# A change to a kernel

A Trainium2 kernel in raw Bass. Each change is traced through the code before it is run; then its result is given, and at the end why.

## The inputs

From the reference program:

~~~python
D_MODEL = 1024
BATCH = 1
SEQ = 512
DEPTH = 1
GRID_W = 64
CTX_LEN = 256
FNET_DIM = 512
FNET_GROUPS = 4
FNET_GROUP_DIM = FNET_DIM // FNET_GROUPS
HG_DIM = 512
HG_HEADS = 4
HG_HEAD_DIM = HG_DIM // HG_HEADS
HG_CHUNK = 16
D_FF = 2816
CONV_K = 3
N_MOD = 6
EPS = 1e-6
OFF_FNET = 0
OFF_Q = OFF_FNET + FNET_DIM
OFF_FF = OFF_Q + HG_DIM
OFF_FB = OFF_FF + HG_DIM
OFF_I = OFF_FB + HG_DIM
OFF_G = OFF_I + HG_DIM
OFF_GA = OFF_G + HG_DIM
OFF_GB = OFF_GA + D_MODEL
IN_DIM = OFF_GB + D_MODEL
DEPTH_2 = 2
N_MIXERS = 2
RET_HEADS = 4
RET_QK_DIM = D_MODEL // RET_HEADS
RET_V_DIM = 2 * D_MODEL // RET_HEADS
RET_CHUNK = 128
DECAY_EXP_FWD = 5.0
DECAY_EXP_BWD = 5.5
ROPE_BASE = 10000.0
CONV_WIDTH = 3
FFN_HIDDEN = -(-8 * D_MODEL // (3 * 256)) * 256
N_RET_LAYERS = (DEPTH_2 + N_MIXERS - 1) // N_MIXERS
N_CONV_LAYERS = DEPTH_2 // N_MIXERS
_drawn_inputs = setup_inputs
def setup_inputs(seed=0):
    out = dict(first_inputs(seed))
    for name, value in second_inputs(seed + 1).items():
        if name != "x":
            out[name + "_2"] = value
    return out
def setup_inputs(seed=0):
    import zlib
    import numpy as np
    out = dict(_drawn_inputs(seed))
    spreads = {}
    factors = {'ctx': 8.0,
     'c_ctx': 8.0,
     'hg_lb': 8.0,
     'hg_onorm_g': 4.394,
     'ffn_conv_b': 8.0,
     'norm_mix_2': 3.888,
     'norm_ffn_2': 6.544,
     'final_norm_2': 2.698}
    for name, (base, spread) in spreads.items():
        noise = np.random.default_rng([zlib.crc32(name.encode()), seed]).standard_normal(out[name].shape)
        drawn = base * np.exp(spread * noise) if base else spread * noise
        out[name] = jnp.asarray(drawn.astype(out[name].dtype))
    for name, factor in factors.items():
        out[name] = (out[name] * factor).astype(out[name].dtype)
    return out
~~~

## The kernel

This version passes the check below. Parts that the changes do not touch are left out, as marked.

~~~python
from contextlib import ExitStack
import numpy as np
import concourse.bass as bass
from concourse import mybir
F32 = mybir.dt.float32
F32R = mybir.dt.float32r
I32 = mybir.dt.int32
ALU = mybir.AluOpType
ACT = mybir.ActivationFunctionType
P = 128
D = 1024
KT = D // P
L, LC = 512, 256
LT, LCT = L // P, LC // P
GRID = 64
ROWS = L // GRID
FF = 2816
# ... lines 18 to 24 stand in the diff
RAW = 2
AHEAD = RING - 1
B_GATES = 0
B_VAL = B_GATES + 8
# ... lines 29 to 36 stand in the diff
B_SW0 = B_RET + 16 * HEADS
B_SD0 = B_SW0 + 2 * HT
B_CIN = B_SD0 + HT
B_COUT = B_CIN + 24
# ... lines 41 to 43 left out
COLS = {}
# ... lines 45 to 52 left out
DEC_W = L + (LT - 1) * P
DEC_N = DEC_W + LCT * L
ROW_C2, ROW_C, ROW_CTX2 = range(3)
FOLDED = [(0, 0, 0, 1), (0, 1, 0, 1), (1, 0, 1, 1), (1, 1, 1, 1),
# ... lines 57 to 62 stand in the diff
    def plus(self, n):
        return Block(self.at + n, self.i, self.per)
    def count(self, n=0):
        return self.at + n if self.i is None else self.i * self.per + (self.at + n)
    def loads(self):
        first = 16 * (self.at // RAW + 1)
        return first if self.i is None else self.i * (16 * self.per // RAW) + first
def program(nc, wstream, ada_kn, ada_nk, x_in, ctx1_in, ctx2_in, cols_in, crow_in, ident_in, masks_in,
            dft1_in, dft2_in, rope_in, dec_in, out):
    with ExitStack() as ctx:
        def sem(name):
            return ctx.enter_context(nc.semaphore(name))
# ... lines 75 to 81 left out
        def sb(name, shape, dt=F32, at=None):
            nbytes = 4 * int(np.prod(shape[1:]))
            return nc.alloc_sbuf_tensor_at(name, shape, dt, offset=region(nbytes) if at is None else at)
# ... lines 85 to 88 left out
        KB = 1024
        r_hx = region(32 * KB)
        hx_hi = sb("hx_hi", [P, KT, L], F32R, r_hx)
        hx_lo = sb("hx_lo", [P, KT, L], F32R, r_hx + 16 * KB)
# ... lines 93 to 99 left out
        ident = sb("ident", [P, P])
# ... lines 101 to 108 left out
        ada = sb("ada", [P, 128])
# ... lines 110 to 115 left out
        r_scr = region(12 * KB)
        r_hc = region(16 * KB)
# ... lines 118 to 125 left out
        for n, at in ((1, r_arena + 72 * KB), (2, r_hx + 16 * KB)):
# ... lines 127 to 136 left out
        r_q, r_k, r_f, r_x, r_v = (r_arena + 16 * KB * n for n in range(5))
        hq = sb("hq", [P, LT, 2, HEADS, P], F32, r_q)
        hk = sb("hk", [P, LT, 2, HEADS, P], F32, r_k)
# ... lines 140 to 151 left out
        kd_x = [sb(f"kd_x{s}", [P, HEADS, P], F32, r_scr + (4 + 2 * s) * KB) for s in range(2)]
# ... lines 153 to 157 left out
        ho = sb("ho", [P, LT, 2, HEADS, P], F32, r_f)
        yb_hi = sb("yb_hi", [P, HEADS, L], F32R, r_q)
        yb_lo = sb("yb_lo", [P, HEADS, L], F32R, r_q + 8 * KB)
# ... lines 161 to 173 stand in the diff
        hid_hi = sb("hid_hi", [P, HT, L], F32R, r_hc)
        hid_lo = sb("hid_lo", [P, HT, L], F32R, r_hc + 44 * KB)
        sgate = [sb(f"sgate{s}", [P, L], F32, r_hc + (88 + 2 * s) * KB) for s in range(2)]
        hidden = [sb(f"hidden{s}", [P, L], F32, r_hc + (92 + 2 * s) * KB) for s in range(2)]
        zpad = [[sb(f"zpad{s}{k}", [P, ROWS + 2, GRID + 2], F32, r_scr + 2656 * (2 * s + k)) for k in range(2)]
# ... lines 179 to 205 left out
        bank = [ctx.enter_context(nc.psum_tensor(f"bank{n}", [P, L], F32)) for n in range(8)]
        bx, by = bank[0:2], bank[2:4]
# ... lines 208 to 212 left out
        hi_ready, lo_ready, block_done = sem("hi_ready"), sem("lo_ready"), sem("block_done")
        x_free, y_free = sem("x_free"), sem("y_free")
        ada_in = [sem(f"ada_in{s}") for s in range(2)]
        ada_done = sem("ada_done")
        ada_cols = sem("ada_cols")
        x_landed, ctx_landed = sem("x_landed"), sem("ctx_landed")
        cols_landed, crow_landed, ident_landed = sem("cols_landed"), sem("crow_landed"), sem("ident_landed")
        dft1_landed, dft2_landed, masks_landed = sem("dft1_landed"), sem("dft2_landed"), sem("masks_landed")
# ... lines 221 to 227 left out
        f_ready, k_ready, v_ready = sem("f_ready"), sem("k_ready"), sem("v_ready")
        kc_level, kc_turned, kd_ready, s0_mm, s_ready = (
            sem("kc_level"), sem("kc_turned"), sem("kd_ready"), sem("s0_mm"), sem("s_ready"))
        gs_ready = sem("gs_ready")
        level_ready, level_mm, chunk_ready = sem("level_ready"), sem("level_mm"), sem("chunk_ready")
        k_gathered = sem("k_gathered")
        k_turned, kd_copied, upd_mm, upd_done = sem("k_turned"), sem("kd_copied"), sem("upd_mm"), sem("upd_done")
        o_mm, o_ready, osq_ready, osum_mm, ostd, orstd, on_ready, yb_f, yb_h, yb_l = (
            sem("o_mm"), sem("o_ready"), sem("osq_ready"), sem("osum_mm"), sem("ostd"), sem("orstd"),
            sem("on_ready"), sem("yb_f"), sem("yb_h"), sem("yb_l"))
        folded = sem("folded")
        pq_mm, pq_ready, ya_mm, ya_f, ya_h, ya_l = (
            sem("pq_mm"), sem("pq_ready"), sem("ya_mm"), sem("ya_f"), sem("ya_h"), sem("ya_l"))
        m_f, m_h, m_l = sem("m_f"), sem("m_h"), sem("m_l")
# ... lines 242 to 266 left out
        n1x, n2, nmx, nffn0, nmix1, nffn1, nf2 = (Norm(shared, (sq, std, std, rstd), n, n) for n in range(7))
        n1c, nmc = (Norm(norm_sems(f"norm_c{n + 1}"), (c_sq[n], c_std[n], c_std[n], c_rstd[n])) for n in range(2))
        nf1 = Norm(norm_sems("norm_f"), (f_sq, f_std, f_root, f_rstd))
        def split_hi(act, b):
            nb = b.plus(AHEAD)
            if nb.at >= N_BLOCKS:
                return
            act.wait_ge(raw_ready[nb.at % RAW], nb.loads())
            if nb.at >= RING:
                act.wait_ge(block_done, nb.count(1 - RING))
            nc.scalar.activation(w_hi[nb.at % RING][:], w_raw[nb.at % RAW][:], ACT.Copy).then_inc(hi_ready, 1)
        def split_lo(dve, b):
            nb = b.plus(AHEAD)
            if nb.at >= N_BLOCKS:
                return
            dve.wait_ge(hi_ready, nb.count(1))
            nc.vector.tensor_tensor(w_lo[nb.at % RING][:], w_raw[nb.at % RAW][:],
                                    w_hi[nb.at % RING][:].bitcast(F32), ALU.subtract).then_inc(lo_ready, 1)
        def ada_load(act, a, i=None, per=0):
            n = a if i is None else i * per + a
            if a >= 2:
                act.wait_ge(ada_done, n - 1)
            src = ada_nk[a] if i is None else ada_nk[bass.ds(n, 1)].rearrange("o p n -> (o p) n")
            act.dma_start(ada_raw[a % 2][:], src).then_inc(ada_in[a % 2], 16)
        def ada_reduce(dve, a, row, i=None, per=0, row_c=None):
            landed = 16 * (a // 2 + 1)
            dve.wait_ge(ada_in[a % 2], landed if i is None else i * (16 * per // 2) + landed)
            n = a if i is None else i * per + a
            w = ada_raw[a % 2]
            if row_c is not None:
                nc.vector.tensor_tensor_reduce(crow[:, ROW_C, :], w[:], crow[:, row_c, :], 1.0, 0.0, ALU.mult, ALU.add,
                                               ada_sum[:, 4 + a % 4:5 + a % 4])
            nc.vector.tensor_tensor_reduce(w[:], w[:], crow[:, row, :], 1.0, 0.0, ALU.mult, ALU.add,
                                           ada_sum[:, a % 4:a % 4 + 1]).then_inc(ada_done, 1)
            dve.wait_ge(ada_done, n + 1)
            bias = COLS["ada_b"] + 16 + a
            if row_c is not None:
                nc.vector.tensor_tensor(ada_c[:, a - 32:a - 31], ada_sum[:, 4 + a % 4:5 + a % 4],
                                        cols[:, bias:bias + 1], ALU.add)
            if i is None:
                dst, bcol = ada[:, a:a + 1], cols[:, bias:bias + 1]
            else:
                dst, bcol = ada[:, bass.ds(n, 1)], cols[:, bass.ds(n + (COLS["ada_b"] + 16), 1)]
            nc.vector.tensor_tensor(dst, ada_sum[:, a % 4:a % 4 + 1], bcol, ALU.add).then_inc(ada_cols, 1)
        def three(out_ap, terms, first, last):
            n = 3 * len(terms)
            at = 0
            for sh, sl, mh, ml in terms:
                for s, m in ((sh, mh), (sh, ml), (sl, mh)):
                    ins = nc.tensor.matmul(out_ap, s, m, start=first and at == 0, stop=last and at == n - 1)
                    at += 1
            return ins
        def wtile(b, t):
            s = b.at % RING
            return w_hi[s][:, t * P:(t + 1) * P], w_lo[s][:, t * P:(t + 1) * P]
# ... lines 322 to 324 left out
        def square(act, nm, j, src, n=L, scale=None):
# ... lines 326 to 329 left out
        def add_square(dve, nm, j, n=L):
# ... lines 331 to 342 left out
        def norm_root(act, nm, n, src_bank, eps=eps_col):
# ... lines 344 to 350 left out
        def norm_rec(dve, nm, n=L):
# ... lines 352 to 376 left out
        def col(name, j, n=1):
            return cols[:, COLS[name] + j:COLS[name] + j + n]
# ... lines 379 to 409 left out
        UPDATES = [(0, 0), (LT - 1, 1), (1, 0), (LT - 2, 1), (2, 0), (LT - 3, 1)]
        JX = {"turn": 0, "gates": 8, "q": 16, "merge": 28, "up": 44, "turn2": 88, "ret": 96, "sw0": 96 + 10 * HEADS - 2}
# ... lines 412 to 414 left out
        JY = {"turn": 0, "gates": 8, "merge": 16, "out": 32, "down": 40, "ret": 48,
              "sw0": 48 + 16 * HEADS}
# ... lines 417 to 422 left out
        def before(base_count, i, per):
            return base_count if i is None else i * per + base_count
# ... lines 425 to 445 left out
        def take_x(pe, job, i=None, per=0):
            if job >= 2:
                pe.wait_ge(x_free, before(job - 1, i, per))
            return bx[job % 2]
        def take_y(pe, job, i=None, per=0):
            if job >= 2:
                pe.wait_ge(y_free, before(job - 1, i, per))
            return by[job % 2]
# ... lines 454 to 506 left out
        def pair_pe(pe, nm, pair, ends=True):
# ... lines 508 to 516 left out
        def block_pe(pe, b, dst):
            pe.wait_ge(lo_ready, b.count(1))
            for k in range(KT):
                wh, wl = wtile(b, k)
                ins = three(dst[:], [(wh, wl, hx_hi[:, k, :], hx_lo[:, k, :])], k == 0, k == KT - 1)
            ins.then_inc(block_done, 1)
# ... lines 523 to 561 left out
        def _(pe):
# ... lines 563 to 596 left out
            for n in range(2, 8):
# ... lines 598 to 600 left out
                for k in range(KT):
                    wh, wl = wtile(b, k)
# ... lines 603 to 624 left out
            for d in range(2):
                for h in range(HEADS):
                    for t in range(LCT):
                        ins = nc.tensor.matmul(bank[4 + d][:, h * P:(h + 1) * P], kd_c[:, d, h, t, :],
# ... lines 629 to 634 stand in the diff
                    for c in (c0, c0 + 1):
                        pe.wait_ge(level_ready, level_step(c0, r, c) + 1)
                        if r >= 1:
                            pe.wait_ge(k_gathered, level_step(c0, r, c) - 2 * (c0 // 2) - 1)
                        for h in range(HEADS):
                            dst = bw[c % 2][:, h * P:(h + 1) * P]
                            if r == 0:
                                ins = nc.tensor.matmul(dst, ksum[c % 2][:, h, :], hq[:, c, 0, h, :],
                                                       start=True, stop=True)
                            else:
# ... lines 645 to 668 stand in the diff
                for h in range(HEADS):
# ... lines 670 to 675 stand in the diff
                    pe.wait_ge(osq_ready, c - 1)
                for h in range(HEADS):
                    dst = bw[c % 2][:, h * P:(h + 1) * P]
                    nc.tensor.matmul(dst, v_x[:, c, h * P:(h + 1) * P], att[c][:, h, :], start=True, stop=False)
# ... lines 680 to 687 left out
            def pq_pe(t):
                for gp in range(2):
                    n = 2 * t + gp
                    if n >= 2:
                        pe.wait_ge(pq_ready, n - 1)
# ... lines 693 to 695 left out
                    ins.then_inc(pq_mm, 1)
            pe.wait_ge(dft1_landed, 16)
            pe.wait_ge(folded, 6)
            for c in range(3):
# ... lines 700 to 711 stand in the diff
            for g in range(HEADS):
                if g >= 2:
                    pe.wait_ge(ya_l, g - 1)
                for n, (t, cs, at, width) in enumerate(FOLDED):
                    ins = nc.tensor.matmul(bw[g % 2][:, at * P:(at + width) * P], pq[:, t, g, cs * P:(cs + 1) * P],
# ... lines 717 to 742 stand in the diff
                return Block(B_UP + u, i, 4), take_x(pe, JX["up"] + u, i, 4)
            pair_pe(pe, n2, [up_job(None, u) for u in range(2)])
            for u in (2, 3):
                block_pe(pe, *up_job(None, u))
# ... lines 747 to 749 left out
            def context_pe(job):
                if job == 0:
                    pe.wait_ge(ctx2_landed, 16)
                if job < 4:
                    for j in (2 * job, 2 * job + 1):
                        dst = take_x(pe, JX["turn2"] + j)
# ... lines 756 to 764 left out
            def wo_pe(b0, jy, i, ready):
                for n in range(4):
                    b = Block(b0 + n, i, 16)
                    pe.wait_ge(lo_ready, b.count(1))
                    for u in range(2):
                        dst = take_y(pe, jy + 2 * n + u, i, 16)
# ... lines 771 to 882 left out
        def swiglu_act(act, w, first_block, jx, jy, ada0_at):
            with act.Fori(0, HT // 2) as i:
                for u in range(2):
# ... lines 886 to 889 left out
                    act.wait_ge(block_done, b.count(1))
                    act.wait_ge(lo_ready, b.count(AHEAD - 1))
                    nc.scalar.activation(sw[u][:], bx[(jx + u) % 2][:], ACT.Silu).then_inc(x_free, 1)
                    split_hi(act, b.plus(1))
                    if ada0_at is not None:
                        ada_load(act, ada0_at + 2 * u + 2, i, 4)
# ... lines 896 to 905 stand in the diff
        def down_act(act, first_block, job0, norms, ada_of, beside):
            ends = [tiles[-1][0].at - first_block for _, tiles in down_jobs(first_block)]
            for n in range(HT + 1):
# ... lines 909 to 911 left out
                for j in range(KT):
                    if ends[j] == n - 1:
                        act.wait_ge(y_free, job0 + j + 1)
# ... lines 915 to 917 left out
        def osqrt(act, c):
            act.wait_ge(osum_mm, c + 1)
            if c >= 1:
                act.wait_ge(orstd, c)
            nc.scalar.activation(std[:], bn[:], ACT.Sqrt, scale=1.0 / P, bias=eps_col[:]).then_inc(ostd, 1)
        @block.scalar
        def _(act):
# ... lines 925 to 958 left out
            for n in range(8):
# ... lines 960 to 966 left out
                nc.scalar.activation(sig[n % 2][:, :L], bx[n % 2][:], ACT.Sigmoid).then_inc(x_free, 1)
                nc.scalar.activation(sig[n % 2][:, L:], by[n % 2][:, :LC], ACT.Sigmoid).then_inc(y_free, 1)
                act.wait_ge(x_free, JX["gates"] + n + 1)
                nc.scalar.activation(hf[:, :, 1 - d, h, :], sig[n % 2][:, :L].rearrange("p (c t) -> p c t", c=LT),
                                     ACT.Identity, scale=oml[:, h:h + 1], bias=lb[:, h:h + 1]).then_inc(f_ready, 1)
                act.wait_ge(y_free, JY["gates"] + n + 1)
                nc.scalar.activation(fc[:, 1 - d, h, :], sig[n % 2][:, L:], ACT.Identity, scale=oml[:, h:h + 1],
# ... lines 974 to 979 stand in the diff
                nc.scalar.activation(dst, six[t][:], ACT.Copy).then_inc(v_ready, 1)
# ... lines 981 to 986 stand in the diff
                ins.then_inc(x_free, 1)
            for g in range(4):
                act.wait_ge(kc_turned, g + 1)
                nc.scalar.activation(kd_c[:, g // 2, 2 * (g % 2):2 * (g % 2) + 2, :, :].rearrange("p h t n -> p (h t n)"),
                                     bw[g % 2][:], ACT.Copy).then_inc(kd_ready, 1)
            for d in range(2):
# ... lines 993 to 1005 stand in the diff
                            if r >= 2:
                                act.wait_ge(level_mm, n - 1)
# ... lines 1008 to 1072 stand in the diff
            def conv_in(i, s, at):
                for k in range(2):
                    b = Block(B_UP + 2 * (at + s) + k, i, 4)
                    split_hi(act, b)
                    act.wait_ge(block_done, b.count(1))
# ... lines 1078 to 1081 left out
                    src = bx[k][:].rearrange("p (r c) -> p r c", r=ROWS)
                    nc.scalar.activation(zpad[s][k][:, 1:ROWS + 1, 1:GRID + 1], src, ACT.Copy)
                    nc.scalar.activation(acc[s][k][:], bx[k][:], ACT.Identity, scale=centre, bias=bias).then_inc(x_free, 1)
            def conv_out(i, s, at):
# ... lines 1086 to 1090 left out
                dst = hid_hi[:, at + s, :] if i is None else \
# ... lines 1092 to 1277 left out
        def down_dve(dve, first_block, job0, gate, norms, ada_of, beside=none):
            jobs = list(down_jobs(first_block))
            inside = 0
            for n in range(HT):
                split_lo(dve, Block(first_block + n))
                ada_of(n)
                for ct, tiles in jobs:
                    if tiles[-1][0].at == first_block + n:
                        if tiles[-1][1] == KT - 1:
                            dve.wait_ge(block_done, first_block + n + 1)
                        else:
                            inside += 1
                            dve.wait_ge(down_done[first_block], inside)
                        nc.vector.scalar_tensor_tensor(out=res[:, ct, :], in0=by[(job0 + ct) % 2][:], scalar=gate(ct),
                                                       in1=res[:, ct, :], op0=ALU.mult, op1=ALU.add)\
                            .then_inc(y_free, 1)
# ... lines 1294 to 1302 stand in the diff
                add_square(dve, nm, j - 1)
        def ybrest(dve, c):
            dve.wait_ge(yb_f, c + 1)
            dve.wait_ge(yb_h, c + 1)
            nc.vector.tensor_tensor(yb_lo[:, :, c * P:(c + 1) * P], yt[c % 2][:].rearrange("p (h n) -> p h n", h=HEADS),
                                    yb_hi[:, :, c * P:(c + 1) * P].bitcast(F32), ALU.subtract).then_inc(yb_l, 1)
        @block.vector
        def _(dve):
# ... lines 1311 to 1344 left out
            for n in range(8):
# ... lines 1346 to 1349 left out
                ada_reduce(dve, n, ROW_C)
                dve.wait_ge(f_ready, 2 * n + 2)
                nc.vector.tensor_scalar(hk[:, :, d, h, :], hf[:, :, 1 - d, h, :], -1.0, 1.0, ALU.mult, ALU.add)\
# ... lines 1353 to 1369 stand in the diff
            dve.wait_ge(s0_mm, 2)
            at = 0
            for c0 in (0, 2):
                for c in (c0, c0 + 1):
                    nc.vector.tensor_tensor(ksum[c % 2][:], hk[:, c, 0, :, :], hk[:, c, 1, :, :], ALU.add)\
# ... lines 1375 to 1382 stand in the diff
                        if r == 0:
                            nc.vector.tensor_tensor(att[c][:], src,
                                                    ident[:].rearrange("p (o n) -> p o n", o=1).to_broadcast([P, HEADS, P]),
                                                    ALU.mult)
                            nc.vector.tensor_tensor(hq[:, c], hq[:, c], hf[:, c], ALU.mult).then_inc(level_ready, 1)
# ... lines 1388 to 1402 left out
            def fold_step(n):
# ... lines 1404 to 1406 left out
                elif n == 1:
                    nc.vector.tensor_tensor(fold[1][:], q[1], q[3], ALU.add).then_inc(folded, 1)
                elif n == 2:
                    nc.vector.tensor_tensor(q[2], q[0], q[2], ALU.subtract).then_inc(folded, 1)
                elif n == 3:
                    nc.vector.tensor_tensor(q[3], q[1], q[3], ALU.subtract).then_inc(folded, 1)
                elif n == 4:
                    dve.wait_ge(folded, 4)
# ... lines 1415 to 1421 stand in the diff
                    dve.wait_ge(upd_done, n - 1)
                old = (S_ENTER_F if d == 0 else S_ENTER_B)[c]
                new = S_ENTER_F[c + 1] if d == 0 else S_ENTER_B[c - 1]
                for h in range(HEADS):
                    ins = nc.vector.scalar_tensor_tensor(out=new[:, h, :], in0=old[:, h, :],
# ... lines 1427 to 1434 stand in the diff
                dve.wait_ge(gs_ready, HEADS)
                if c >= 2:
                    dve.wait_ge(yb_l, c - 1)
                y3 = yt[c % 2][:].rearrange("p (h n) -> p h n", h=HEADS)
                nc.vector.tensor_tensor(y3, ho[:, c, 0, :, :], rstd[:].rearrange("p (h n) -> p h n", h=HEADS),
                                        ALU.mult).then_inc(on_ready, 1)
                dve.wait_ge(on_ready, c + 1)
                nc.vector.tensor_tensor(y3, y3, gs[:, :, c * P:(c + 1) * P], ALU.mult).then_inc(yb_f, 1)
                if c >= 1:
                    ybrest(dve, c - 1)
            ybrest(dve, LT - 1)
            for g in range(HEADS):
# ... lines 1447 to 1470 stand in the diff
                                               in1=cols[:, gain_at:gain_at + 8], op0=ALU.add,
# ... lines 1472 to 1478 stand in the diff
            dve.wait_ge(n2.lo, n2.tiles + KT)
            with dve.Fori(0, HT // 2) as i:
                for s in range(2):
                    dve.wait_ge(x_free, before(JX["up"] + 2 * s + 2, i, 4))
# ... lines 1483 to 1762 left out
def stream_blocks(inputs):
    def tiles(w, cols=P):
        r, n = w.shape
        return w.reshape(r // P, P, n // cols, cols).transpose(2, 1, 0, 3)
# ... lines 1767 to 1770 left out
    def rows(w):
        return w.reshape(4, 2, P, L).transpose(0, 2, 1, 3)
    def pairs(a, b):
        return np.stack([a, b], 1).reshape((-1,) + a.shape[1:])
    w_in = inputs["w_in"][0]
# ... lines 1776 to 1784 stand in the diff
    for h in range(HEADS):
        parts += [tiles(ret[:, h * 256:(h + 1) * 256]), tiles(ret[:, D + h * 256:D + (h + 1) * 256])]
        parts += outs[h - 1:h]
        gate = tiles(ret[:, 4 * D + h * L:4 * D + (h + 1) * L])
        early = 2 if h == 0 else 0
# ... lines 1790 to 1799 left out
def small_columns(inputs):
    def col(v):
        return v.reshape(-1, P).T
# ... lines 1803 to 1806 left out
    parts = [col(inputs["c"][0]), col(inputs["c_ctx"]), col(inputs["norm1_g"][0]), col(inputs["norm2_g"][0]),
# ... lines 1808 to 1824 left out
    dft2 = np.stack([c0, -s0, c2, -s2, c1, c3, -s1, -s3, -s1, s3, -c1, c3], 1)
# ... lines 1826 to 1833 left out
    scale = 256.0 ** -0.5
# ... lines 1835 to 1846 left out
    inputs = {k: np.asarray(v) for k, v in inputs.items()}
# ... lines 1848 to 1868 left out
~~~

## The check

Each version is built for the chip and then run in the instruction-level simulator with its race detector on. The run must end, and the outputs must be finite and agree with the reference within bounds. A version can fail by a data race, a semaphore race, a deadlock, NaN or inf, wrong values, a read of memory that it has not written, or a refusal by the build. The simulator fills memory that was never written with NaN and refuses most reads of bytes that still belong to an earlier tile.

## Change 1, to the kernel above

~~~diff
--- before.py
+++ after.py
@@ -18,7 +18,7 @@
 HT = FF // P
 HEADS = 4
 LEVELS = 7
-STEPS = LT * (LEVELS + 1) // 8
+STEPS = 2 * (LEVELS + 1) * LT // 2
 EPS = 1e-6
 BLK = KT * P
 RING = 4
@@ -29,8 +29,9 @@
 B_Q = B_VAL + 4
 B_FNET = B_Q + 4
 B_G = B_FNET + 4
-B_MERGE = B_G + 4
-B_OUT = B_MERGE + 24
+B_GATE = B_G + 4
+B_MERGE = B_GATE + 10
+B_OUT = B_MERGE + 14
 B_UP = B_OUT + 8
 B_DOWN = B_UP + 2 * HT
 B_RET = B_DOWN + HT
@@ -57,6 +58,13 @@
           (2, 0, 2, 2), (2, 1, 2, 2), (3, 0, 2, 2), (3, 1, 2, 2)]
 FOLDED_TABLE = [0, 1, 2, 3, 4, 6, 8, 10]
 TAPS = [(k, t) for t in range(9) if t != 4 for k in range(2)]
+MERGED = [("gate", 5, 0), ("gate", 5, 1), ("join", 0), ("gate", 6, 0), ("join", 1), ("gate", 6, 1), ("join", 2),
+          ("gate", 7, 0), ("join", 3), ("gate", 7, 1), ("join", 4), ("join", 5), ("join", 6), ("join", 7)]
+BEHIND_SCAN, BEHIND_UPDATES, BEHIND_READOUT = 110, 128, 144
+def scan_units(step):
+    return step * BEHIND_SCAN // STEPS
+def ends(lo, hi):
+    return [m for m in range(18) if lo < KT * (m + 1) <= hi]
 class Block:
     def __init__(self, at, i=None, per=0):
         self.at, self.i, self.per = at, i, per
@@ -161,13 +169,14 @@
         ut = sb("ut", [P, HEADS, L], F32, r_hc)
         gs = sb("gs", [P, HEADS, L], F32, r_hc + 8 * KB)
         pq = sb("pq", [P, LT, HEADS, 2 * P], F32, r_k)
-        dft2 = sb("dft2", [P, 12, P], F32, r_v + 8 * KB)
+        dft2 = sb("dft2", [P, 12, P], F32, r_v)
         fold = [sb(f"fold{s}", [P, HEADS, P], F32, r_scr + 2 * KB * s) for s in range(2)]
         ya_hi = sb("ya_hi", [P, HEADS, L], F32R, r_x)
         ya_lo = sb("ya_lo", [P, HEADS, L], F32R, r_x + 8 * KB)
         yt = [sb(f"yt{s}", [P, L], F32, r_scr + (8 + 2 * s) * KB) for s in range(2)]
-        gate_a = [sb(f"gate_a{s}", [P, L], F32, r_scr + 2 * KB * s) for s in range(2)]
-        gate_b = [sb(f"gate_b{s}", [P, L], F32, r_scr + (4 + 2 * s) * KB) for s in range(2)]
+        gate_at = [[r_f + 2 * KB, r_v + 8 * KB], [r_f + 6 * KB, r_v + 10 * KB], [r_f + 10 * KB, r_f + 14 * KB],
+                   [r_v + 12 * KB, r_v + 14 * KB]] + [[r_hc + 4 * n * KB, r_hc + (4 * n + 2) * KB] for n in range(4)]
+        gate = [[sb(f"gate{u}_{kind}", [P, L], F32, gate_at[u][kind]) for kind in range(2)] for u in range(KT)]
         mt = [sb(f"mt{s}", [P, L], F32, r_scr + (8 + 2 * s) * KB) for s in range(2)]
         m_hi = sb("m_hi", [P, KT, L], F32R, r_k)
         m_lo = sb("m_lo", [P, KT, L], F32R, r_f)
@@ -629,6 +638,20 @@
                                                v_c[:, t, h * P:(h + 1) * P], start=(t == 0), stop=(t == LCT - 1))
                 ins.then_inc(s0_mm, 1)
             pe.wait_ge(x_free, JX["q"] + 4)
+            dense_at = [0]
+            def dense_pe(upto):
+                while dense_at[0] < upto:
+                    m, k = divmod(dense_at[0], KT)
+                    b = Block(B_FNET + m)
+                    if k == 0:
+                        take_x(pe, JX["q"] + 4 + m)
+                        pe.wait_ge(lo_ready, b.count(1))
+                    wh, wl = wtile(b, k)
+                    ins = three(bx[(JX["q"] + 4 + m) % 2][:], [(wh, wl, hx_hi[:, k, :], hx_lo[:, k, :])],
+                                k == 0, k == KT - 1)
+                    if k == KT - 1:
+                        ins.then_inc(block_done, 1)
+                    dense_at[0] += 1
             step = 0
             for c0 in (0, 2):
                 for r in range(LEVELS + 1):
@@ -645,24 +668,21 @@
                                 ins = nc.tensor.matmul(dst, level_k[c % 2][:, h * P:(h + 1) * P],
                                                        pair_halves(hq, c, r - 1, h), start=True, stop=True)
                         ins.then_inc(level_mm, 1)
-                        b, part = Block(B_FNET + step // STEPS), step % STEPS
-                        if part == 0:
-                            fg = take_x(pe, JX["q"] + 4 + step // STEPS)
-                            pe.wait_ge(lo_ready, b.count(1))
-                        for k in range(part * KT // STEPS, (part + 1) * KT // STEPS):
-                            wh, wl = wtile(b, k)
-                            ins = three(fg[:], [(wh, wl, hx_hi[:, k, :], hx_lo[:, k, :])], k == 0, k == KT - 1)
-                        if part == STEPS - 1:
-                            ins.then_inc(block_done, 1)
                         step += 1
-            pe.wait_ge(x_free, JX["merge"])
-            for n, (c, d) in enumerate(UPDATES):
+                        dense_pe(scan_units(step))
+            def turn_keys(n):
+                c, d = UPDATES[n]
                 pe.wait_ge(chunk_ready, c + 1)
                 if n >= 2:
                     pe.wait_ge(kd_copied, n - 1)
                 for h in range(HEADS):
-                    ins = nc.tensor.transpose(bx[n % 2][:, h * P:(h + 1) * P], hk[:, c, d, h, :], ident[:])
+                    ins = nc.tensor.transpose(bank[4 + n % 2][:, h * P:(h + 1) * P], hk[:, c, d, h, :], ident[:])
                 ins.then_inc(k_turned, 1)
+            pe.wait_ge(s_ready, 2)
+            for n in range(2):
+                turn_keys(n)
+            for n, (c, d) in enumerate(UPDATES):
+                dense_pe(BEHIND_SCAN + (n + 1) * (BEHIND_UPDATES - BEHIND_SCAN) // len(UPDATES))
                 pe.wait_ge(kd_copied, n + 1)
                 if n >= 2:
                     pe.wait_ge(upd_done, n - 1)
@@ -670,6 +690,8 @@
                     ins = nc.tensor.matmul(by[n % 2][:, h * P:(h + 1) * P], kd_x[n % 2][:, h, :],
                                            v_x[:, c, h * P:(h + 1) * P], start=True, stop=True)
                 ins.then_inc(upd_mm, 1)
+                if n + 2 < len(UPDATES):
+                    turn_keys(n + 2)
             pe.wait_ge(upd_done, len(UPDATES))
             def o_pe(c):
                 if c >= 2:
@@ -700,12 +722,16 @@
                 o_pe(c)
             osum_pe(0)
             o_pe(3)
+            dense_pe(BEHIND_UPDATES + 5)
             osum_pe(1)
             pq_pe(0)
             osum_pe(2)
+            dense_pe(BEHIND_UPDATES + 9)
             pq_pe(1)
+            dense_pe(BEHIND_UPDATES + 13)
             osum_pe(3)
             pq_pe(2)
+            dense_pe(BEHIND_READOUT)
             pq_pe(3)
             pe.wait_ge(pq_ready, 2 * LT)
             pe.wait_ge(dft2_landed, 16)
@@ -717,26 +743,20 @@
                                            dft2[:, FOLDED_TABLE[n]:FOLDED_TABLE[n] + width, :].rearrange("p w n -> p (w n)"),
                                            start=n == 0, stop=n == len(FOLDED) - 1, skip_group_check=True)
                 ins.then_inc(ya_mm, 1)
-            with pe.Fori(0, 2) as i:
-                for u in range(4):
-                    for kind in range(2):
-                        b = Block(B_MERGE + 3 * u + kind, i, 12)
-                        dst = take_x(pe, JX["merge"] + 2 * u + kind, i, 8)
-                        pe.wait_ge(lo_ready, b.count(1))
-                        for k in range(KT):
-                            wh, wl = wtile(b, k)
-                            ins = three(dst[:], [(wh, wl, hx_hi[:, k, :], hx_lo[:, k, :])], k == 0, k == KT - 1)
-                        ins.then_inc(block_done, 1)
-                    b = Block(B_MERGE + 3 * u + 2, i, 12)
-                    pe.wait_ge(lo_ready, b.count(1))
-                    pe.wait_ge(ya_l, HEADS)
-                    pe.wait_ge(yb_l, LT)
-                    for br, (yh, yl) in enumerate(((ya_hi, ya_lo), (yb_hi, yb_lo))):
-                        dst = take_y(pe, JY["merge"] + 2 * u + br, i, 8)
-                        for k in range(HEADS):
-                            wh, wl = wtile(b, HEADS * br + k)
-                            ins = three(dst[:], [(wh, wl, yh[:, k, :], yl[:, k, :])], k == 0, k == HEADS - 1)
-                    ins.then_inc(block_done, 1)
+            for n, (what, u, *kind) in enumerate(MERGED):
+                b = Block(B_MERGE + n)
+                if what == "gate":
+                    block_pe(pe, b, take_x(pe, JX["merge"] + 2 * u + kind[0]))
+                    continue
+                pe.wait_ge(lo_ready, b.count(1))
+                pe.wait_ge(ya_l, HEADS)
+                pe.wait_ge(yb_l, LT)
+                for br, (yh, yl) in enumerate(((ya_hi, ya_lo), (yb_hi, yb_lo))):
+                    dst = take_y(pe, JY["merge"] + 2 * u + br)
+                    for k in range(HEADS):
+                        wh, wl = wtile(b, HEADS * br + k)
+                        ins = three(dst[:], [(wh, wl, yh[:, k, :], yl[:, k, :])], k == 0, k == HEADS - 1)
+                ins.then_inc(block_done, 1)
             square_pe(pe, B_OUT, JY["out"], m_hi, m_lo, m_l)
             norm_pe(pe, n2, L, bn)
             def up_job(i, u):
@@ -896,10 +916,11 @@
                     act.wait_ge(y_free, before(jy + u + 1, i, 2))
                     nc.scalar.activation(hid_hi[:, bass.ds(i * 2 + u, 1), :].rearrange("p o n -> p (o n)"), sw[u][:],
                                          ACT.Copy).then_inc(sw_h[w], 1)
-        def square_act(act, first_block, job0, nm):
+        def square_act(act, first_block, job0, nm, beside=none):
             for j in range(KT + 1):
                 if j < KT:
                     split_hi(act, Block(first_block + j))
+                    beside(j)
                 if j >= 1:
                     act.wait_ge(y_free, job0 + j)
                     square(act, nm, j - 1, res)
@@ -974,6 +995,7 @@
                                      bias=lb[:, h:h + 1]).then_inc(f_ready, 1)
             for n in range(4):
                 split_hi(act, Block(B_VAL + n))
+                ada_load(act, 9 + n)
             act.wait_ge(block_done, B_VAL + 4)
             for t in range(LT + LCT):
                 dst = v_x[:, t, :] if t < LT else v_c[:, t - LT, :]
@@ -981,6 +1003,7 @@
             for n in range(4):
                 b = Block(B_Q + n)
                 split_hi(act, b)
+                ada_load(act, 13 + n)
                 act.wait_ge(block_done, b.count(1))
                 for d in range(2):
                     ins = nc.scalar.activation(hq[:, :, d, n, :], bx[n % 2][:].rearrange("p (c t) -> p c t", c=LT), ACT.Silu)
@@ -993,13 +1016,24 @@
                 act.wait_ge(s0_mm, d + 1)
                 nc.scalar.activation(s_init[:, d, :, :].rearrange("p h n -> p (h n)"), bank[4 + d][:], ACT.Copy)\
                     .then_inc(s_ready, 1)
+            def dense_out(m):
+                src = bx[(JX["q"] + 4 + m) % 2]
+                act.wait_ge(block_done, B_FNET + m + 1)
+                if m < HEADS:
+                    nc.scalar.activation(ut[:, m, :], src[:], ACT.Copy).then_inc(x_free, 1)
+                elif m < 2 * HEADS:
+                    nc.scalar.activation(gs[:, m - HEADS, :], src[:], ACT.Silu).then_inc(x_free, 1)
+                else:
+                    u, kind = divmod(m - 2 * HEADS, 2)
+                    nc.scalar.activation(gate[u][kind][:], src[:], ACT.Sigmoid).then_inc(x_free, 1)
+            def gain_gs(h):
+                act.wait_ge(x_free, JX["q"] + 4 + HEADS + h + 1)
+                nc.scalar.activation(gs[:, h, :], gs[:, h, :], ACT.Copy, scale=col("onorm", h)).then_inc(gs_ready, 1)
+            split_hi(act, Block(B_FNET))
             step = 0
             for c0 in (0, 2):
                 for r in range(LEVELS + 1):
                     for c in (c0, c0 + 1):
-                        fg, h = step // STEPS, step // STEPS % HEADS
-                        if step % STEPS == 0:
-                            split_hi(act, Block(B_FNET + fg))
                         if r >= 1:
                             n = level_step(c0, r, c)
                             act.wait_ge(level_ready, n + 1)
@@ -1008,65 +1042,82 @@
                             nc.scalar.activation(level_k[c % 2][:].rearrange(
                                 "p (b h i) -> p b h i", h=2, i=1 << (r - 1)), pair_halves(hk, c, r - 1), ACT.Copy)\
                                 .then_inc(k_gathered, 1)
-                        if step % STEPS == STEPS - 1:
-                            act.wait_ge(block_done, B_FNET + fg + 1)
-                            if fg < HEADS:
-                                nc.scalar.activation(ut[:, h, :], bx[fg % 2][:], ACT.Copy).then_inc(x_free, 1)
-                            else:
-                                nc.scalar.activation(gs[:, h, :], bx[fg % 2][:], ACT.Silu).then_inc(x_free, 1)
+                        if step >= 1:
+                            for m in ends(scan_units(step - 1), scan_units(step)):
+                                dense_out(m)
+                                split_hi(act, Block(B_FNET + m + 1))
+                                if m in range(HEADS + 1, 2 * HEADS + 1):
+                                    gain_gs(m - HEADS - 1)
                         step += 1
-            act.wait_ge(x_free, JX["merge"])
-            for h in range(HEADS):
-                nc.scalar.activation(gs[:, h, :], gs[:, h, :], ACT.Copy, scale=col("onorm", h)).then_inc(gs_ready, 1)
-            for n in range(len(UPDATES)):
-                act.wait_ge(k_turned, n + 1)
-                if n >= 2:
-                    act.wait_ge(upd_mm, n - 1)
-                nc.scalar.activation(kd_x[n % 2][:].rearrange("p h n -> p (h n)"), bx[n % 2][:], ACT.Copy)\
-                    .then_inc(kd_copied, 1)
-            act.wait_ge(chunk_ready, LT)
-            act.dma_start(dft2[:], dft2_in).then_inc(dft2_landed, 16)
-            for c in range(LT):
+            for m in ends(scan_units(STEPS - 1), BEHIND_SCAN):
+                dense_out(m)
+                split_hi(act, Block(B_FNET + m + 1))
+            each = (BEHIND_UPDATES - BEHIND_SCAN) // len(UPDATES)
+            for n in range(len(UPDATES) + 1):
+                if n < len(UPDATES):
+                    act.wait_ge(k_turned, n + 1)
+                    if n >= 2:
+                        act.wait_ge(upd_mm, n - 1)
+                    nc.scalar.activation(kd_x[n % 2][:].rearrange("p h n -> p (h n)"), bank[4 + n % 2][:], ACT.Copy)\
+                        .then_inc(kd_copied, 1)
+                if n >= 1:
+                    for m in ends(BEHIND_SCAN + (n - 1) * each, BEHIND_SCAN + n * each):
+                        dense_out(m)
+                        split_hi(act, Block(B_FNET + m + 1))
+            def readout(c):
                 act.wait_ge(o_mm, c + 1)
                 nc.scalar.activation(ho[:, c, 0, :, :].rearrange("p h n -> p (h n)"), bw[c % 2][:], ACT.Copy)\
                     .then_inc(o_ready, 1)
                 if c >= 2:
                     act.wait_ge(osum_mm, c - 1)
                 nc.scalar.activation(sq[c % 2][:], bw[c % 2][:], ACT.Square).then_inc(osq_ready, 1)
-                if c >= 1:
-                    osqrt(act, c - 1)
-            for c in range(LT):
-                for n in (2 * c, 2 * c + 1):
-                    act.wait_ge(pq_mm, n + 1)
-                    nc.scalar.activation(pq[:, n // 2, 2 * (n % 2):2 * (n % 2) + 2, :].rearrange("p g n -> p (g n)"),
-                                         by[n % 2][:], ACT.Copy).then_inc(pq_ready, 1)
-                if c == 1:
-                    osqrt(act, LT - 1)
+            def channels(n):
+                act.wait_ge(pq_mm, n + 1)
+                nc.scalar.activation(pq[:, n // 2, 2 * (n % 2):2 * (n % 2) + 2, :].rearrange("p g n -> p (g n)"),
+                                     by[n % 2][:], ACT.Copy).then_inc(pq_ready, 1)
+            def branch_hi(c):
                 act.wait_ge(yb_f, c + 1)
                 nc.scalar.activation(yb_hi[:, :, c * P:(c + 1) * P],
                                      yt[c % 2][:].rearrange("p (h n) -> p h n", h=HEADS), ACT.Copy).then_inc(yb_h, 1)
+            readout(0)
+            readout(1)
+            osqrt(act, 0)
+            readout(2)
+            osqrt(act, 1)
+            readout(3)
+            act.dma_start(dft2[:], dft2_in).then_inc(dft2_landed, 16)
+            for n in (0, 1):
+                channels(n)
+            osqrt(act, 2)
+            for n in (2, 3):
+                channels(n)
+            branch_hi(0)
+            split_hi(act, Block(B_FNET + 17))
+            osqrt(act, 3)
+            for n in (4, 5):
+                channels(n)
+            branch_hi(1)
+            for n in (6, 7):
+                channels(n)
+            for m in (16, 17):
+                dense_out(m)
+            for c in (2, 3):
+                branch_hi(c)
             for g in range(HEADS):
                 act.wait_ge(ya_mm, g + 1)
                 nc.scalar.activation(in_order(ya_hi, g), by_phase(bw[g % 2]), ACT.Copy).then_inc(ya_h, 1)
-            act.wait_ge(yb_l, LT)
-            act.wait_ge(ya_l, HEADS)
-            with act.Fori(0, 2) as i:
-                for u in range(4):
-                    for kind in range(2):
-                        b = Block(B_MERGE + 3 * u + kind, i, 12)
-                        split_hi(act, b)
-                        ada_load(act, 9 + 3 * u + kind, i, 12)
-                        act.wait_ge(block_done, b.count(1))
-                        nc.scalar.activation((gate_a if kind == 0 else gate_b)[u % 2][:], bx[kind][:], ACT.Sigmoid)\
-                            .then_inc(x_free, 1)
-                    b = Block(B_MERGE + 3 * u + 2, i, 12)
-                    split_hi(act, b)
-                    ada_load(act, 9 + 3 * u + 2, i, 12)
-                    act.wait_ge(m_f, before(u + 1, i, 4))
-                    nc.scalar.activation(m_hi[:, bass.ds(i * 4 + u, 1), :].rearrange("p o n -> p (o n)"), mt[u % 2][:],
-                                         ACT.Copy).then_inc(m_h, 1)
+            for n, (what, u, *kind) in enumerate(MERGED):
+                b = Block(B_MERGE + n)
+                split_hi(act, b)
+                ada_load(act, 17 + n)
+                if what == "gate":
+                    act.wait_ge(block_done, b.count(1))
+                    nc.scalar.activation(gate[u][kind[0]][:], bx[kind[0]][:], ACT.Sigmoid).then_inc(x_free, 1)
+                else:
+                    act.wait_ge(m_f, u + 1)
+                    nc.scalar.activation(m_hi[:, u, :], mt[u % 2][:], ACT.Copy).then_inc(m_h, 1)
             act.wait_ge(m_l, KT)
-            square_act(act, B_OUT, JY["out"], n2)
+            square_act(act, B_OUT, JY["out"], n2, lambda j: ada_load(act, 31 + j) if j < 2 else None)
             norm_root(act, n2, L, bn)
             norm_hi(act, n2, L, lambda j: ada[:, 8 + j:9 + j], hx_hi)
             act.wait_ge(n2.lo, n2.tiles + KT)
@@ -1294,9 +1345,10 @@
                         for nm in norms:
                             add_square(dve, nm, ct - 1)
                         beside(ct)
-        def square_dve(dve, first_block, job0, gate, nm):
+        def square_dve(dve, first_block, job0, gate, nm, beside=none):
             for j in range(KT):
                 split_lo(dve, Block(first_block + j))
+                beside(j)
                 dve.wait_ge(block_done, first_block + j + 1)
                 nc.vector.scalar_tensor_tensor(out=res[:, j, :], in0=by[(job0 + j) % 2][:], scalar=gate(j),
                                                in1=res[:, j, :], op0=ALU.mult, op1=ALU.add).then_inc(y_free, 1)
@@ -1353,17 +1405,22 @@
                     .then_inc(k_ready, 1)
                 nc.vector.tensor_scalar(kc[:, d, h, :], fc[:, 1 - d, h, :], -1.0, 1.0, ALU.mult, ALU.add)\
                     .then_inc(k_ready, 1)
-            for n in range(4):
-                split_lo(dve, Block(B_VAL + n))
-            dve.wait_ge(k_ready, 16)
-            for l in range(LEVELS + 1):
-                if l >= 1:
+            def context_level(l):
+                if l == 0:
+                    dve.wait_ge(k_ready, 16)
+                else:
                     dve.wait_ge(kc_level, l)
                 t_in = fc[:].rearrange("p d h n -> p (d h n)") if l == 0 else tc[(l - 1) % 2][:, :2 * HEADS * LC >> l]
                 t_out = tc[l % 2][:, :2 * HEADS * LC >> (l + 1)] if l < LEVELS else None
                 decay_keys(kc, t_in, l, t_out).then_inc(kc_level, 1)
             for n in range(4):
+                split_lo(dve, Block(B_VAL + n))
+                ada_reduce(dve, 8 + n, ROW_C)
+                for l in (2 * n, 2 * n + 1):
+                    context_level(l)
+            for n in range(4):
                 split_lo(dve, Block(B_Q + n))
+                ada_reduce(dve, 12 + n, ROW_C)
             dve.wait_ge(x_free, JX["q"] + 4)
             dve.wait_ge(masks_landed, 16)
             dve.wait_ge(kd_ready, 4)
@@ -1375,8 +1432,11 @@
                         .then_inc(level_ready, 1)
                 for r in range(LEVELS + 1):
                     for c in (c0, c0 + 1):
-                        if at % STEPS == STEPS // 2:
-                            split_lo(dve, Block(B_FNET + at // STEPS))
+                        if at == 0:
+                            split_lo(dve, Block(B_FNET))
+                        if at >= 2:
+                            for m in ends(scan_units(at - 2), scan_units(at - 1)):
+                                split_lo(dve, Block(B_FNET + m + 1))
                         at += 1
                         dve.wait_ge(level_mm, at)
                         src = bw[c % 2][:].rearrange("p (h n) -> p h n", h=HEADS)
@@ -1415,7 +1475,14 @@
                     nc.vector.tensor_tensor(q[0], fold[0][:], fold[1][:], ALU.add).then_inc(folded, 1)
                 else:
                     nc.vector.tensor_tensor(q[1], fold[0][:], fold[1][:], ALU.subtract).then_inc(folded, 1)
+            each = (BEHIND_UPDATES - BEHIND_SCAN) // len(UPDATES)
             for n, (c, d) in enumerate(UPDATES):
+                if n == 0:
+                    for m in ends(scan_units(STEPS - 2), BEHIND_SCAN):
+                        split_lo(dve, Block(B_FNET + m + 1))
+                if n >= 2:
+                    for m in ends(BEHIND_SCAN + (n - 2) * each, BEHIND_SCAN + (n - 1) * each):
+                        split_lo(dve, Block(B_FNET + m + 1))
                 fold_step(n)
                 dve.wait_ge(upd_mm, n + 1)
                 if n >= 2:
@@ -1427,8 +1494,12 @@
                                                          scalar=ttot[:, c, HEADS * (1 - d) + h:HEADS * (1 - d) + h + 1],
                                                          in1=by[n % 2][:, h * P:(h + 1) * P], op0=ALU.mult, op1=ALU.add)
                 ins.then_inc(upd_done, 1)
+            for m in ends(BEHIND_UPDATES - 2 * each, BEHIND_UPDATES):
+                split_lo(dve, Block(B_FNET + m + 1))
             dve.wait_ge(o_mm, LT)
             for c in range(LT):
+                if c == 2:
+                    split_lo(dve, Block(B_FNET + 17))
                 dve.wait_ge(ostd, c + 1)
                 nc.vector.reciprocal(rstd[:], std[:]).then_inc(orstd, 1)
                 dve.wait_ge(orstd, c + 1)
@@ -1447,24 +1518,23 @@
                 dve.wait_ge(ya_h, g + 1)
                 nc.vector.tensor_tensor(in_order(ya_lo, g), by_phase(bw[g % 2]), in_order(ya_hi, g).bitcast(F32),
                                         ALU.subtract).then_inc(ya_l, 1)
-            with dve.Fori(0, 2) as i:
-                for u in range(4):
-                    for kind in range(3):
-                        split_lo(dve, Block(B_MERGE + 3 * u + kind, i, 12))
-                        ada_reduce(dve, 8 + 3 * u + kind, ROW_C, i, 12)
-                    dve.wait_ge(block_done, Block(B_MERGE + 3 * u + 2, i, 12).count(1))
-                    dve.wait_ge(x_free, before(JX["merge"] + 2 * u + 2, i, 8))
-                    nc.vector.tensor_tensor(gate_a[u % 2][:], gate_a[u % 2][:], by[0][:], ALU.mult).then_inc(y_free, 1)
-                    nc.vector.tensor_tensor(gate_b[u % 2][:], gate_b[u % 2][:], by[1][:], ALU.mult).then_inc(y_free, 1)
-                    dve.wait_ge(y_free, before(JY["merge"] + 2 * u + 2, i, 8))
-                    nc.vector.tensor_tensor(mt[u % 2][:], gate_a[u % 2][:], gate_b[u % 2][:], ALU.add).then_inc(m_f, 1)
-                    dve.wait_ge(m_f, before(u + 1, i, 4))
-                    dve.wait_ge(m_h, before(u + 1, i, 4))
-                    ms = bass.ds(i * 4 + u, 1)
-                    nc.vector.tensor_tensor(m_lo[:, ms, :].rearrange("p o n -> p (o n)"), mt[u % 2][:],
-                                            m_hi[:, ms, :].rearrange("p o n -> p (o n)").bitcast(F32),
-                                            ALU.subtract).then_inc(m_l, 1)
-            dve.wait_ge(ada_cols, 32)
+            for n, (what, u, *kind) in enumerate(MERGED):
+                b = Block(B_MERGE + n)
+                split_lo(dve, b)
+                ada_reduce(dve, 16 + n, ROW_C)
+                if what == "gate":
+                    continue
+                dve.wait_ge(block_done, b.count(1))
+                dve.wait_ge(x_free, JX["merge"] + 2 * u + 2)
+                for kind in range(2):
+                    nc.vector.tensor_tensor(gate[u][kind][:], gate[u][kind][:], by[kind][:], ALU.mult).then_inc(y_free, 1)
+                dve.wait_ge(y_free, JY["merge"] + 2 * u + 2)
+                nc.vector.tensor_tensor(mt[u % 2][:], gate[u][0][:], gate[u][1][:], ALU.add).then_inc(m_f, 1)
+                dve.wait_ge(m_f, u + 1)
+                dve.wait_ge(m_h, u + 1)
+                nc.vector.tensor_tensor(m_lo[:, u, :], mt[u % 2][:], m_hi[:, u, :].bitcast(F32), ALU.subtract)\
+                    .then_inc(m_l, 1)
+            dve.wait_ge(ada_cols, 30)
             def modulation(at, gain_at, count, v=0, src=None):
                 s = ada if src is None else src
                 nc.vector.scalar_tensor_tensor(out=mod_a[:, v, :], in0=s[:, at:at + 8], scalar=1.0,
@@ -1472,7 +1542,9 @@
                                                op1=ALU.mult).then_inc(mod_ready, 1)
                 dve.wait_ge(mod_ready, count)
             modulation(16, COLS["norm2"], 3)
-            square_dve(dve, B_OUT, JY["out"], lambda j: ada[:, j:j + 1], n2)
+            square_dve(dve, B_OUT, JY["out"], lambda j: ada[:, j:j + 1], n2,
+                       lambda j: ada_reduce(dve, 30 + j, ROW_C) if j < 2 else None)
+            dve.wait_ge(ada_cols, 32)
             dve.wait_ge(y_free, JY["out"] + 8)
             norm_rec(dve, n2)
             norm_lo(dve, n2, res, L, lambda j: mod_a[:, 0, j:j + 1], lambda j: ada[:, 8 + j:9 + j], hx_hi, hx_lo)
@@ -1776,9 +1848,11 @@
     fnet, q, f_f, f_b, val, g = (w_in[:, n * L:(n + 1) * L] for n in range(6))
     gate_a, gate_b = w_in[:, 6 * L:6 * L + D], w_in[:, 6 * L + D:]
     wab = np.concatenate([tiles(inputs["w_a"][0]), tiles(inputs["w_b"][0])], 2)
-    merge = np.stack([tiles(gate_a), tiles(gate_b), wab], 1).reshape(-1, P, KT, P)
+    gates = [tiles(gate_a), tiles(gate_b)]
+    early = pairs(gates[0][:5], gates[1][:5])
+    merge = np.stack([wab[u] if what == "join" else gates[kind[0]][u] for what, u, *kind in MERGED])
     up = inputs["ffn_up"][0]
-    parts = [tiles(f_f), tiles(f_b), rows(val), tiles(q), tiles(fnet), tiles(g), merge, tiles(inputs["w_out"][0]),
+    parts = [tiles(f_f), tiles(f_b), rows(val), tiles(q), tiles(fnet), tiles(g), early, merge, tiles(inputs["w_out"][0]),
              pairs(tiles(up[:, :FF]), tiles(up[:, FF:])), tall(inputs["ffn_down"][0])]
     ret, w_o = inputs["ret_w_qkvg_2"][0], inputs["ret_w_o_2"][0]
     outs = [tiles(w_o[h * L:(h + 1) * L]).reshape(4, 2, P, HEADS, P).transpose(0, 2, 1, 3, 4) for h in range(HEADS)]
~~~

### Trace

1. Hunks in order.
 - Constants: `STEPS`, `B_GATE`, `B_MERGE`, `MERGED`, `ends`, `scan_units`.
 - SBUF: `dft2` moves from `r_v + 8 * KB` to `r_v`. `gate_a`/`gate_b` become `gate[u][kind]`, in r_f, r_v and r_hc.
 - PE scan: `dense_pe` issues 18 blocks in bx. Transposes move to `bank[4 + n % 2]`. Dense work goes between updates and readout. The merge Fori becomes `MERGED`.
 - ACT: earlier ada loads, `dense_out`, `gain_gs`, reordered readout, straight merge, `beside` in `square_act`.
 - DVE: `context_level` and ada reduces among the value blocks, new `split_lo` places, straight merge.
 - Host: `early` and `merge` weight order.

2. Counts. `STEPS` = 2·8·4//2 = 32, and the scan has 2·8·2 = 32 steps. Blocks: 4 + 4 + 10 = 18, so 144 units = `BEHIND_READOUT`. `MERGED` has 6 gates and 8 joins = 14, and 10 + 14 = 24, so `B_OUT` does not move. X jobs 20..37 are dense, then 28+2u+kind = 38..43 for u = 5..7, then "up" at 44. Bank parity: (20+m)%2 = m%2, and merge uses `bx[kind]`; both agree. The host stream is `pairs(gates[0][:5], gates[1][:5])`, which is `divmod(m - 8, 2)` order, followed by `MERGED` order. It agrees.

3. Is every block split once and in order? ACT: `split_hi(F)`, then F+m+1 behind each `dense_out(m)`. Scan ACT ranges cover (0, 106], m = 0..12. (106,110] is empty. Updates, each = 3: n=1 covers 112 (m=13), n=4 covers 120 (m=14), n=6 covers 128 (m=15). F+17 is explicit. DVE: the scan covers (0, 103], m = 0..11; n==0 covers (103,110], m=12; n=2 gives m=13; n=5 gives m=14; the tail (122,128] gives m=15; F+17 at c==2. Both lists are F..F+17 without gap or repeat.

4. Can the scan deadlock? PE block m waits `x_free` >= 19+m, which is `dense_out(m-2)`, and lo of F+m, which is `split_lo(F+m-3)`. Take m=9: it starts at unit 72, inside the range after PE step 21 (scan(22)=75). It needs `dense_out(7)`, unit 64, done at ACT step 19 (scan(19)=65), whose gather needs only DVE work after step 17. DVE at `at` waits for ACT step `at-1`, which waits for PE step `at-2`; that is backward in time. A raw slot for F+m+4 needs lo of F+m+2, two blocks earlier. At the c0 boundary, `ksum` is issued before the r loop, so steps 16 and 17 are ready. No cycle.

5. Transposes: can `turn_keys(0)`, waiting only `chunk_ready` 1, overwrite a bank that DVE still reads for c=2? That needs bw to include bank 4. The definition of bw is left out. The earlier code wrote s0 to `bank[4 + d]`, read by ACT, and then wrote bw in the scan with no `s_ready` wait; with bw on banks 4 and 5 nothing printed would have ordered that, so bw appears to be elsewhere. The new `pe.wait_ge(s_ready, 2)` covers the s_init reads. For n >= 2, `kd_copied` n-1 covers reuse, and all six copies precede osum. kd_x reuse is held by `act.wait_ge(upd_mm, n - 1)`.

6. Updates in order. PE n=0: dense to 113 ends block 13 and starts 14, needing `dense_out(12)` from ACT step 31. PE n=3: dense to 122 ends 14 and starts 15, needing `dense_out(13)` at ACT n=1, which needs `k_turned` 2 and block 13 only. ACT n=4 needs `k_turned` 5, from after update 2. DVE n=5 needs hi of F+18, from ACT n=4. All of these are reachable.

7. Readout. PE: o(0..2), osum0, o3, dense 133, osum1, pq0, osum2, dense 137, pq1, dense 141, osum3, pq2, dense 144, pq3. ACT `osqrt(1)` needs `orstd` 1; DVE gives it after `o_mm` 4, and o3 needs only `osq_ready` 2. `split_hi(F+17)` needs block 16 done, in dense 137, before pq1; ACT passes channels 2, 3 first, consistent. DVE c==1 ends in `ybrest(0)`, needing `branch_hi(0)`; its `orstd` 2 was given earlier, so `osqrt(2)` passes. DVE c==2 waits hi of F+20, issued right after `branch_hi(0)`. `osqrt(3)` gets `orstd` 3 before `ybrest(1)` needs `branch_hi(1)`. No cycle.

8. Who owns the gate bytes? ho[c,0] is r_f+4c..4c+2 KB, so r_f+2, 6, 10, 14 KB are the d=1 holes. hf appears to fill r_f earlier (its line is left out). gate[0][0] (m=8) is written at ACT step 21, after `level_ready` for c0=2, so chunk 0 is finished. gate[1][0] (m=10) is similar. gate[2][0] (m=12) comes at step 31, when chunk 2 may still run its last level; the printed read of hf[c] is at r == 0, and the context form reads tc after level 0. The scan's own deeper reads are left out. gate[2][1] follows `k_turned` 2, hence `chunk_ready` 4.

9. r_v+8..12 KB is written at m=9 and 11, in the scan, where dft2 formerly waited for `chunk_ready` LT. Is something live there? The tile at that address is left out. r_v+12..16 KB is written only at m=14, 15, after `chunk_ready` 4. No printed line shows a reader, so neither a fault nor a full closure follows.

10. gate[4], gate[5] overlay ut: `dense_out(16)` follows `channels(7)`, hence `pq_mm` 8, and ut's readers are done. gate[6], gate[7] overlay gs: `branch_hi(3)` waited `yb_f` 4. m_lo[:, u] is r_f+2u KB: m_lo[1] covers gate[0][0] after join 0, m_lo[3] gate[1][0] after join 1, m_lo[5] and m_lo[7] gate[2] after join 2. DVE does both, with waits on `m_f` and `m_h` between. dft2 spans r_v..+6 KB, and its DMA is issued after `readout(3)` waited `o_mm` 4, so v_x reads are over if v_x is there.

11. Ada. Loads 9..12, 13..16, 17..30, 31, 32; reduces 8..11, 12..15, 16..29, 30, 31. Load 13 waits `ada_done` 12, reduce 11 in DVE value n=3; load 32 waits 31, reduce 30 at j=0. Context levels run 0..7, with `kc_level` waited as before. `ada_cols` 30 covers columns 0..23, which modulation(16) and the gates use; 32 is waited before later use.

12. Merge. Join u waits `x_free` 30+2u: u=4 gives 38, exactly `dense_out(17)`; u=5 gives 40. `take_y(16+2u)` waits 15+2u, met by join u-1's two increments. mt reuse is held by `m_h`. ACT is the only `x_free` source here, and the Trainium skill states that ScalarE's queue is strict FIFO. PSUM: Sigmoid reads of bx and DVE reads of by touch different banks, each behind `block_done`, as the skill's bank rule demands.

13. Names: `beside` defaults to `none`, which `down_dve` already uses as a default. `ends` is rebound only in `down_act` and as a parameter of `pair_pe`. Whether left-out code in the DVE body rebinds `gate` is not shown.

14. Weighing: no printed line yields a fault. The riskiest new access is gate[2][0] on r_f+10 KB at step 31; the `level_ready` wait of that step and hf's read at r == 0 close it as far as shown. The gates at r_v+8 KB rest on a left-out address. The forecast is a pass, with an SBUF race as the main alternative.

Verdict before the run: it passes the check (chance of passing: 77 in 100).

### Result

The version passed the check.

## Why change 1 passed

A near version deadlocked:

~~~text
DeadlockException: Deadlock detected!
simulate(): machine quiescent with 42 timeline(s) still parked — deadlock:
  core 0 I-11015: parked on SemWait { wait: SyncWait { sync_type: semaphore, id: 163, ant_name: Some("yb_h"), wait_mode: sem_ge_imm, wait_value: Some(1), wait_reg: None }, receive_overhead_ns: 7 }
  core 0 I-13678: parked on SemWait { wait: SyncWait { sync_type: semaphore, id: 225, ant_name: Some("norm_lo"), wait_mode: sem_ge_imm, wait_value: Some(16), wait_reg: None }, receive_overhead_ns: 35 }
[cut]
~~~

From that version to this one:

~~~diff
--- before.py
+++ after.py
@@ -1092,7 +1092,7 @@
             for n in (2, 3):
                 channels(n)
+            branch_hi(0)
             split_hi(act, Block(B_FNET + 17))
             osqrt(act, 3)
-            branch_hi(0)
             for n in (4, 5):
                 channels(n)
~~~

The easiest place to break was the ACT/DVE handshake in the readout. DVE ends its c == 1 trip with `ybrest(dve, c - 1)`, that is `ybrest(0)`, whose `dve.wait_ge(yb_h, c + 1)` asks for `yb_h` 1; only then can c == 2 run `nc.vector.reciprocal(rstd[:], std[:]).then_inc(orstd, 1)`, the third `orstd`. `osqrt(act, 3)` waits for `act.wait_ge(orstd, c)`, that is 3. So `branch_hi(0)`, which raises `yb_h` to 1, must stand before `osqrt(act, 3)` in ACT's in-order stream, and here it does. It needs only `yb_f` 1, from DVE's c == 0 trip.

The near version had `branch_hi(0)` behind `osqrt(act, 3)`. ACT waits for `orstd` 3, DVE waits for `yb_h` 1, and each increment sits behind the other's wait. The message names one side, I-11015 parked on `yb_h` with wait_value 1. ACT's side is likely, since the printed part does not show it; the `norm_lo` wait is likely downstream.

The rule comes from the code and from the skill page that calls ScalarE and VectorE queues strict FIFO. The moved line cures this cycle in the simulator; a chip was not run.

The trace in hindsight. The forecast was right. Step 7 decided it: "DVE c==1 ends in `ybrest(0)`, needing `branch_hi(0)`", and it placed `osqrt(3)` after that call, which is the order the near version broke. Step 14 ranked a gate buffer as the riskiest access, while the known break was this handshake, already closed in step 7.

Steps 5, 8, 9 and 13 rested partly on left-out lines: the banks of `bw`, the deeper reads of `hf`, the tile at `r_v + 8 * KB`, and a rebinding of `gate`. The pass settles them for the simulated run only.

To carry over. When waits and producers are reordered on two in-order engines, write both streams side by side and check that each increment precedes, on its own engine, every wait that the other engine can satisfy only after receiving it.
